# A change to a kernel

A Trainium2 kernel in Tile. Each change is traced through the code before it is run; then its result is given, and at the end why.

## The inputs

From the reference program:

~~~python
D_MODEL = 2048
BATCH = 1
SEQ = 256
DEPTH = 1
N_BRANCH = 4
BRANCH_W = D_MODEL // 4
FOX_HEADS = 8
FOX_HD = BRANCH_W // FOX_HEADS
Q_BLOCK = 128
CONV_W = BRANCH_W
CONV_K = 31
GLA_HEADS = 4
GLA_DK = BRANCH_W // 2
GLA_DV = BRANCH_W
GLA_HK = GLA_DK // GLA_HEADS
GLA_HV = GLA_DV // GLA_HEADS
GLA_RANK = 16
GLA_TEMP = 16.0
GLA_CHUNK = 16
POOL_GROUPS = 4
POOL_GW = BRANCH_W // POOL_GROUPS
POOL_WINDOWS = (2, 4, 8, 16)
D_FF = 5632
FFN_K = 3
EPS = 1e-6
IN_SIZES = (BRANCH_W, BRANCH_W, BRANCH_W, FOX_HEADS,
            2 * CONV_W,
            GLA_DK, GLA_DK, GLA_DV, GLA_RANK, GLA_DV,
            BRANCH_W,
            N_BRANCH * D_MODEL)
D_IN = sum(IN_SIZES)
kernel_name = "hybrid_fox_conformer_gla_pool_block"
_first_inputs = setup_inputs
_narrow_inputs = setup_inputs
~~~

The reference program's inputs, by name, type and shape:

~~~text
x: float32 [1, 256, 2048]
norm1_g: float32 [1, 2048]
w_in: float32 [1, 2048, 12824]
fox_fb: float32 [1, 8]
fox_qg: float32 [1, 64]
fox_kg: float32 [1, 64]
conv_dw: float32 [1, 31, 512]
conv_db: float32 [1, 512]
conv_ln_g: float32 [1, 512]
conv_ln_b: float32 [1, 512]
gla_wa: float32 [1, 16, 256]
gla_ba: float32 [1, 256]
gla_og: float32 [1, 512]
pool_w: float32 [1, 4, 128, 128]
pool_scale: float32 [1, 512]
gate_b: float32 [1, 8192]
w_branch: float32 [1, 4, 512, 2048]
w_out: float32 [1, 2048, 2048]
norm2_g: float32 [1, 2048]
ffn_up: float32 [1, 2048, 11264]
ffn_dw: float32 [1, 3, 11264]
ffn_db: float32 [1, 11264]
ffn_down: float32 [1, 5632, 2048]
~~~

## The kernel

This version passes the check below.

~~~python
from contextlib import ExitStack
import numpy as np
import concourse.bass as bass
import concourse.tile as tile
from concourse import mybir
from concourse._compat import with_exitstack
F32 = mybir.dt.float32
F32R = mybir.dt.float32r
U8 = mybir.dt.uint8
AF = mybir.ActivationFunctionType
ALU = mybir.AluOpType
AX = mybir.AxisListType
PSUM = bass.MemoryType.PSUM
P = 128
S = 256
NT = 2
D = 2048
KT = D // P
BW = 512
NB = 4
DFF = 5632
NPAIR = DFF // BW
FH, FD = 8, 64
GH = 4
CK = 31
EPS = 1e-6
C_FOX, W_FOX = 0, 1544
C_CZ = 1544
C_GQ, C_GK = 2568, 2824
C_GV, W_GLA = 3080, 1040
C_PZ = 4120
C_GT = 4632
LEVELS = (64, 32, 16, 8, 4, 2, 1)
NEG = -1e30
LOAD = 4 * BW
WR = 3
DOWN = (3, 3, 2, 3)
WINDOWS = (2, 4, 8, 16)
K_ID = 0
K_T = 128
K_TLO = K_T + 7 * 128
K_TUP = K_TLO + 128
K_M = K_TUP + 128
K_CB = K_M + 7 * 128
K_RC = K_CB + 256
K_SEL = K_RC + 64
K_MS = K_SEL + 1024
K_ALL = K_MS + 2
def shape_constants():
    c = np.zeros((P, K_ALL), np.float32)
    u = np.arange(P)[:, None]
    t = np.arange(P)[None, :]
    c[:, K_ID : K_ID + P] = u == t
    for i, h in enumerate(LEVELS):
        same = u // h == t // h
        up = (t // h) % 2 == 1
        c[:, K_T + i * P : K_T + (i + 1) * P] = same & np.where(up, u <= t, u > t)
        c[:, K_M + i * P : K_M + (i + 1) * P] = (u // (2 * h) == t // (2 * h)) & ((u // h) % 2 == 0) & up
    c[:, K_TLO : K_TLO + P] = u > t
    c[:, K_TUP : K_TUP + P] = u <= t
    c[:, K_CB + P : K_CB + 2 * P] = np.where(t <= u, 0.0, NEG)
    for g, w in enumerate(WINDOWS):
        c[:, K_RC + 16 * g : K_RC + 16 * (g + 1)] = 1.0 / np.minimum(np.arange(16) + 1, w)
    for h in range(FH):
        for r in (h, FH + h):
            r += 64 * (h % 2)
            c[r, K_SEL + h * P : K_SEL + (h + 1) * P] = 1.0
    for b in (0, 64):
        c[b : b + 8, K_MS + 1] = 1.0
        c[b + 8 : b + 16, K_MS] = 1.0
        c[b + 8 : b + 16, K_MS + 1] = -1.0
    return c
@with_exitstack
def layer(ctx, tc, a):
    nc = tc.nc
    V, A, T = nc.vector, nc.scalar, nc.tensor
    w_in = a["w_in"][0]
    w_out = a["w_out"][0]
    w_branch = a["w_branch"][0]
    ffn_up = a["ffn_up"][0]
    ffn_down = a["ffn_down"][0]
    cst = ctx.enter_context(tc.tile_pool(name="cst", bufs=1))
    wp = ctx.enter_context(tc.tile_pool(name="wp", bufs=3))
    ap_ = ctx.enter_context(tc.tile_pool(name="act", bufs=4))
    accp = ctx.enter_context(tc.tile_pool(name="accp", bufs=4, space=PSUM))
    tpp = ctx.enter_context(tc.tile_pool(name="tpp", bufs=2, space=PSUM))
    mxp = ctx.enter_context(tc.tile_pool(name="mxp", bufs=2, space=PSUM))
    ident = cst.tile([P, P], F32, name="ident")
    A.dma_start(out=ident, in_=a["consts"][:, K_ID : K_ID + P])
    ones = cst.tile([P, P], F32, name="ones")
    V.memset(ones, 1.0)
    vecT = cst.tile([P, 5, P], F32, name="vecT")
    bg = []
    credit = [0.0]
    def pump(ns):
        credit[0] += ns
        while bg and credit[0] > 0:
            try:
                credit[0] -= next(bg[0])
            except StopIteration:
                bg.pop(0)
        if not bg:
            credit[0] = 0.0
    later = []
    def step(ns):
        if later:
            later.pop(0)()
        else:
            pump(ns)
    def flush():
        while later:
            later.pop(0)()
    def drain():
        while bg:
            for _ in bg[0]:
                pass
            bg.pop(0)
        credit[0] = 0.0
    def wtile(name, dt, ks, n, size, bufs=None):
        w = wp.tile([P, size], dt, name=name, bufs=bufs)
        return w[:, : ks * n].rearrange("p (j n) -> p j n", j=ks)
    def units(src, c0, n, nk, ks, ahead):
        for k0 in range(0, nk, ks):
            if k0 % ahead == 0:
                m = min(ahead, nk - k0)
                raw = wtile("wr", F32, m, n, LOAD, WR)
                nc.sync.dma_start(
                    out=raw,
                    in_=src[k0 * P : (k0 + m) * P, c0 : c0 + n].rearrange("(j p) n -> p j n", p=P),
                )
            part = raw[:, k0 % ahead : k0 % ahead + ks]
            hi = wtile("wh", F32R, ks, n, 2 * BW)
            A.copy(out=hi, in_=part)
            lo = wtile("wl", F32R, ks, n, 2 * BW)
            V.tensor_tensor(out=lo, in0=part, in1=hi.bitcast(F32), op=ALU.subtract)
            yield k0, hi, lo
    def prod_tok(src, c0, n, stat, budget=1200.0, tail=False):
        nk = len(stat)
        acc = [accp.tile([P, 512], F32, name="acc") for _ in range(NT)]
        for k0, hi, lo in units(src, c0, n, nk, 2, LOAD // 512):
            for ts in ((0,), (1,)) if tail and k0 + 2 == nk else ((0, 1),):
                for j in range(2):
                    xh, xl = stat[k0 + j]
                    for t in ts:
                        s = slice(t * P, (t + 1) * P)
                        o = acc[t][:, :n]
                        T.matmul(o, xh[:, s], hi[:, j], start=(k0 + j == 0), stop=False)
                        T.matmul(o, xl[:, s], hi[:, j], start=False, stop=False)
                for j in range(2):
                    xh, _ = stat[k0 + j]
                    for t in ts:
                        s = slice(t * P, (t + 1) * P)
                        T.matmul(
                            acc[t][:, :n], xh[:, s], lo[:, j], start=False, stop=(k0 + j == nk - 1)
                        )
            step(budget)
        return acc
    def prod_feat(src, c0, stat, budget=1200.0, ahead=None):
        nk = len(stat)
        acc = [accp.tile([P, 512], F32, name="acc") for _ in range(2)]
        for k0, hi, lo in units(src, c0, 256, nk, 4, ahead or LOAD // 256):
            for j in range(4):
                xh, xl = stat[k0 + j]
                for f in range(2):
                    fs = slice(f * P, (f + 1) * P)
                    o = acc[f][:, :S]
                    T.matmul(o, hi[:, j, fs], xh, start=(k0 + j == 0), stop=False)
                    T.matmul(o, hi[:, j, fs], xl, start=False, stop=False)
            for j in range(4):
                xh, _ = stat[k0 + j]
                for f in range(2):
                    fs = slice(f * P, (f + 1) * P)
                    T.matmul(acc[f][:, :S], lo[:, j, fs], xh, start=False, stop=(k0 + j == nk - 1))
            step(budget)
        return [x[:, :S] for x in acc]
    def rsqrt(pool, ssq, n, scale, tag):
        v = pool.tile([P, n], F32, name=tag + "v", tag=tag + "v")
        V.tensor_scalar(v, ssq, scale, EPS, ALU.mult, ALU.add)
        r = pool.tile([P, n], F32, name=tag + "r", tag=tag + "r")
        A.activation(r, v, AF.Sqrt)
        V.reciprocal(out=r, in_=r)
        e = pool.tile([P, n], F32, name=tag + "e", tag=tag + "e")
        V.tensor_tensor(out=e, in0=v, in1=r, op=ALU.mult)
        V.tensor_tensor(out=e, in0=e, in1=r, op=ALU.mult)
        V.tensor_scalar(e, e, -0.5, 1.5, ALU.mult, ALU.add)
        V.tensor_tensor(out=r, in0=r, in1=e, op=ALU.mult)
        return r
    def split_out(hi, lo, src, scale=None):
        if scale is None:
            A.copy(out=hi, in_=src)
            V.tensor_tensor(out=lo, in0=src, in1=hi.bitcast(F32), op=ALU.subtract)
        else:
            A.activation(hi, src, AF.Identity, scale=scale)
            V.scalar_tensor_tensor(
                out=lo, in0=src, scalar=scale, in1=hi.bitcast(F32), op0=ALU.mult, op1=ALU.subtract
            )
    def act_tiles():
        return (
            ap_.tile([P, 4, S], F32R, name="ah", tag="ah"),
            ap_.tile([P, 4, S], F32R, name="al", tag="al"),
        )
    def transposed(get, scales=None, tiles=None):
        hi, lo = tiles or act_tiles()
        for b in range(2):
            pt = tpp.tile([P, 2, S], F32, name="pt")
            for i in range(2):
                for t in range(NT):
                    T.transpose(pt[:, i, t * P : (t + 1) * P], get(t, 2 * b + i), ident)
            if scales is None:
                split_out(hi[:, 2 * b : 2 * b + 2], lo[:, 2 * b : 2 * b + 2], pt)
            else:
                for i in range(2):
                    split_out(hi[:, 2 * b + i], lo[:, 2 * b + i], pt[:, i], scales[2 * b + i])
        return hi, lo
    def stationary(pairs):
        return [(hi[:, j], lo[:, j]) for hi, lo in pairs for j in range(4)]
    VEC = {}
    with ExitStack() as ph1:
        p1 = ph1.enter_context(tc.tile_pool(name="p1", bufs=1))
        gp = ph1.enter_context(tc.tile_pool(name="gp", bufs=5))
        op_ = ph1.enter_context(tc.tile_pool(name="op", bufs=2))
        rstd = cst.tile([P, NT], F32, name="rstd")
        rbc = cst.tile([P, S], F32, name="rbc")
        y = p1.tile([P, NT, D], F32, name="y")
        xin = a["x"][0].rearrange("(t p) d -> p t d", p=P)
        n1row = p1.tile([16, P], F32, name="n1row")
        A.dma_start(out=n1row, in_=a["norm1_g"][0].rearrange("(r c) -> r c", c=P))
        n1g = p1.tile([P, 16], F32, name="n1g")
        ssq = p1.tile([P, NT, 4], F32, name="ssq")
        hT = [act_tiles() for _ in range(4)]
        hS = stationary(hT)
        def make_h(q):
            qs = slice(q * BW, (q + 1) * BW)
            nc.sync.dma_start(out=y[:, :, qs], in_=xin[:, :, qs])
            if q == 0:
                pv = mxp.tile([P, 512], F32, name="mx")
                T.transpose(pv[:, :16], n1row, ident[:16, :16])
                V.tensor_copy(out=n1g, in_=pv[:, :16])
            transposed(
                lambda t, i: y[:, t, (4 * q + i) * P : (4 * q + i + 1) * P],
                [n1g[:, 4 * q + i : 4 * q + i + 1] for i in range(4)],
                hT[q],
            )
            for t in range(NT):
                sq = gp.tile([P, NT, BW], F32, name="gt")
                A.activation(sq[:, 0], y[:, t, qs], AF.Square, accum_out=ssq[:, t, q : q + 1])
        def make_rstd():
            s1 = p1.tile([P, NT], F32, name="ssq1")
            V.tensor_reduce(out=s1, in_=ssq, axis=AX.X, op=ALU.add)
            V.tensor_copy(out=rstd, in_=rsqrt(p1, s1, NT, 1.0 / D, "x"))
            for t in range(NT):
                rb = p1.tile([P, P], F32, name="rb")
                V.tensor_scalar(rb, ones, rstd[:, t : t + 1], None, ALU.mult)
                pb = mxp.tile([P, 512], F32, name="mx")
                T.matmul(pb[:, :P], rb, ident, start=True, stop=True)
                V.tensor_copy(out=rbc[:, t * P : (t + 1) * P], in_=pb[:, :P])
        def load_vectors(pool):
            vrow = pool.tile([P, 5, P], F32, name="vrow")
            def rows(name, src, tl, r0, r1):
                A.dma_start(out=vrow[r0:r1, tl, :], in_=src)
                VEC[name] = (tl, r0)
            rows("n2", a["norm2_g"][0].rearrange("(r c) -> r c", c=P), 0, 0, 16)
            rows("ps", a["pool_scale"][0].rearrange("(r c) -> r c", c=P), 0, 16, 20)
            rows("og", a["gla_og"][0].rearrange("(r c) -> r c", c=P), 0, 20, 24)
            rows("lg", a["conv_ln_g"][0].rearrange("(r c) -> r c", c=P), 0, 24, 28)
            rows("lb", a["conv_ln_b"][0].rearrange("(r c) -> r c", c=P), 0, 28, 32)
            rows("cb", a["conv_db"][0].rearrange("(r c) -> r c", c=P), 0, 32, 36)
            for r0, nm in ((36, "fox_qg"), (37, "fox_kg")):
                for i in range(2):
                    A.dma_start(out=vrow[r0 : r0 + 1, 0, i * FD : (i + 1) * FD], in_=a[nm])
            VEC["qg"], VEC["kg"] = (0, 36), (0, 37)
            rows("cw", a["conv_dw"][0].rearrange("k (r c) -> (k r) c", c=P), 1, 0, 124)
            fdw = a["ffn_dw"][0].rearrange("k (r c) -> (k r) c", c=P)
            A.dma_start(out=vrow[:, 2, :], in_=fdw[0:128])
            A.dma_start(out=vrow[:, 3, :], in_=fdw[128:256])
            A.dma_start(out=vrow[0:8, 4, :], in_=fdw[256:264])
            VEC["fw"] = (2, 0)
            rows("fb", a["ffn_db"][0].rearrange("(r c) -> r c", c=P), 4, 8, 96)
            for tl, n in ((0, 38), (1, 124), (2, 128), (3, 128), (4, 96)):
                pv = mxp.tile([P, 512], F32, name="mx")
                T.transpose(pv[:, :n], vrow[:n, tl, :], ident[:n, :n])
                V.tensor_copy(out=vecT[:, tl, :n], in_=pv[:, :n])
        def vec(name, i=0):
            tl, r0 = VEC[name]
            q = tl * P + r0 + i
            return vecT[:, q // P, q % P : q % P + 1]
        def o_tiles():
            return (
                op_.tile([P, 4, S], F32R, name="oh", tag="oh"),
                op_.tile([P, 4, S], F32R, name="ol", tag="ol"),
            )
        def z_tok(dst, c0, w, n):
            for b0 in range(0, w, n):
                m = min(n, w - b0)
                acc = prod_tok(w_in, c0 + b0, m, hS)
                for t in range(NT):
                    A.activation(
                        dst[:, t, b0 : b0 + m], acc[t][:, :m], AF.Identity, scale=rstd[:, t : t + 1]
                    )
        def z_feat(dst, c0, scale=None, ahead=None):
            acc = prod_feat(w_in, c0, hS, ahead=ahead)
            for f in range(2):
                if scale is None:
                    V.tensor_tensor(out=dst[f], in0=acc[f], in1=rbc, op=ALU.mult)
                else:
                    V.scalar_tensor_tensor(
                        out=dst[f], in0=acc[f], scalar=scale, in1=rbc, op0=ALU.mult, op1=ALU.mult
                    )
        def gates(n):
            out = []
            for d in range(4):
                bias = gp.tile([P, BW], F32, name="gb", tag="gb", bufs=3)
                col = n * D + d * BW
                nc.sync.dma_start(
                    out=bias, in_=a["gate_b"][0:1, col : col + BW].partition_broadcast(P)
                )
                acc = prod_tok(w_in, C_GT + col, BW, hS)
                g = gp.tile([P, NT, BW], F32, name="gt")
                for t in range(NT):
                    V.scalar_tensor_tensor(
                        out=g[:, t], in0=acc[t], scalar=rstd[:, t : t + 1], in1=bias,
                        op0=ALU.mult, op1=ALU.add,
                    )
                A.activation(g, g, AF.Sigmoid)
                out.append(g)
            return out
        def branch(n, g, oT, first=False, done=None):
            st = stationary([oT])
            for d in range(4):
                acc = prod_tok(w_branch[n], d * BW, BW, st)
                for t in range(NT):
                    yd = y[:, t, d * BW : (d + 1) * BW]
                    if first:
                        V.tensor_tensor(out=yd, in0=acc[t], in1=g[d][:, t], op=ALU.mult)
                    else:
                        V.tensor_tensor(out=g[d][:, t], in0=acc[t], in1=g[d][:, t], op=ALU.mult)
                        V.tensor_tensor(out=yd, in0=yd, in1=g[d][:, t], op=ALU.add)
                if done is not None:
                    done(d)
        def bcast(ap, dim, n):
            ap = ap.unsqueeze(dim)
            shape = list(ap.shape)
            shape[dim] = n
            return ap.to_broadcast(shape)
        def pool_branch(pp, pw, sA, oT):
            s0, s1 = sA
            sm = pp.tile([P, 4, S], F32, name="pmix")
            for g in range(4):
                src, dst = (s0, s1)
                for i in range(g + 1):
                    sh = 1 << i
                    V.tensor_tensor(
                        out=dst[:, 16:], in0=src[:, g, 16:] if i == 0 else src[:, 16:],
                        in1=src[:, g, 16 - sh : 16 + S - sh] if i == 0 else src[:, 16 - sh : 16 + S - sh],
                        op=ALU.add,
                    )
                    src, dst = dst, (s1 if dst is not s1 else pool_tmp)
                    yield 340
                V.tensor_tensor(
                    out=sm[:, g, 0:16], in0=src[:, 16:32], in1=rc[:, 16 * g : 16 * g + 16], op=ALU.mult
                )
                V.tensor_tensor(
                    out=sm[:, g, 0:16], in0=sm[:, g, 0:16], in1=s0[:, g, 16:32], op=ALU.subtract
                )
                V.scalar_tensor_tensor(
                    out=sm[:, g, 16:], in0=src[:, 32:], scalar=1.0 / WINDOWS[g], in1=s0[:, g, 32:],
                    op0=ALU.mult, op1=ALU.subtract,
                )
                yield 600
            for g in range(4):
                pm = mxp.tile([P, 512], F32, name="mx")
                T.matmul(pm[:, :S], pw[:, g], sm[:, g], start=True, stop=True)
                split_out(oT[0][:, g], oT[1][:, g], pm[:, :S], vec("ps", g))
                yield 340
        def conv_branch(pp, up, gt, oT):
            A.activation(gt, gt, AF.Sigmoid)
            V.tensor_tensor(out=up[:, :, CK - 1 :], in0=up[:, :, CK - 1 :], in1=gt, op=ALU.mult)
            yield 1100
            acc = pp.tile([P, 4, S], F32, name="cacc")
            for j in range(CK):
                for c in range(4):
                    if j == 0:
                        V.tensor_scalar(
                            acc[:, c], up[:, c, 0:S], vec("cw", c), vec("cb", c), ALU.mult, ALU.add
                        )
                    else:
                        V.scalar_tensor_tensor(
                            out=acc[:, c], in0=up[:, c, j : j + S], scalar=vec("cw", 4 * j + c),
                            in1=acc[:, c], op0=ALU.mult, op1=ALU.add,
                        )
                    yield 340
            nrm = pp.tile([P, NT, BW], F32, name="cnrm")
            for t in range(NT):
                pt = mxp.tile([P, 512], F32, name="mx")
                for c in range(4):
                    T.transpose(pt[:, c * P : (c + 1) * P], acc[:, c, t * P : (t + 1) * P], ident)
                st = pp.tile([P, 6], F32, name="cst6", bufs=2)
                V.bn_stats(out=st, in_=pt)
                mv = pp.tile([P, 2], F32, name="cmv", bufs=2)
                V.bn_aggr(out=mv, in_=st)
                r = rsqrt(pp, mv[:, 1:2], 1, 1.0, f"cv{t}")
                V.tensor_scalar(nrm[:, t], pt, mv[:, 0:1], r, ALU.subtract, ALU.mult)
                yield 2000
            for b in range(2):
                pt = mxp.tile([P, 512], F32, name="mx")
                ov = pp.tile([P, 2, S], F32, name="cov", bufs=2)
                for i in range(2):
                    c = 2 * b + i
                    for t in range(NT):
                        T.transpose(
                            pt[:, i * S + t * P : i * S + (t + 1) * P],
                            nrm[:, t, c * P : (c + 1) * P], ident,
                        )
                    A.activation(
                        ov[:, i], pt[:, i * S : (i + 1) * S], AF.Silu, bias=vec("lb", c), scale=vec("lg", c)
                    )
                split_out(oT[0][:, 2 * b : 2 * b + 2], oT[1][:, 2 * b : 2 * b + 2], ov)
                yield 700
        def logsig(pp, src, n, tag):
            e = pp.tile([P, n], F32, name=tag + "e")
            A.activation(e, src, AF.Abs)
            A.activation(e, e, AF.Exp, scale=-1.0)
            A.activation(e, e, AF.Ln, bias=1.0)
            return e
        def gla_branch(pp, zc, gqT, gkT, tms, msk, wab, oT):
            aug = pp.tile([32, S], F32, name="aug")
            V.memset(aug, 1.0)
            pa = mxp.tile([P, 512], F32, name="mx")
            for t in range(NT):
                T.transpose(pa[:16, t * P : (t + 1) * P], zc[:, t, 512:528], ident)
            V.tensor_copy(out=aug[0:16], in_=pa[:16, :S])
            lh = pp.tile([P, NT, 256], F32R, name="lh")
            ll = pp.tile([P, NT, 256], F32R, name="ll")
            pl = mxp.tile([P, 512], F32, name="mx")
            for t in range(NT):
                T.matmul(
                    pl[:, t * 256 : (t + 1) * 256], aug[0:17, t * P : (t + 1) * P], wab[0:17],
                    start=True, stop=True,
                )
            e = logsig(pp, pl, 512, "gl")
            la = pp.tile([P, 512], F32, name="la")
            V.tensor_scalar(la, pl, 0.0, 1.0 / 16.0, ALU.min, ALU.mult)
            V.scalar_tensor_tensor(
                out=la, in0=e, scalar=-1.0 / 16.0, in1=la, op0=ALU.mult, op1=ALU.add
            )
            split_out(lh.rearrange("p t d -> p (t d)"), ll.rearrange("p t d -> p (t d)"), la)
            yield 2500
            sr = pp.tile([P, NT, BW], F32, name="sr")
            A.activation(sr, zc[:, :, 528:1040], AF.Sigmoid)
            V.tensor_tensor(out=sr, in0=sr, in1=zc[:, :, 528:1040], op=ALU.mult)
            yield 1100
            go = pp.tile([P, NT, BW], F32, name="go")
            gss = pp.tile([P, NT * GH], F32, name="gss")
            X = pp.tile([P, 2, NT, 8, P], F32, name="gx")
            for dt in range(2):
                ds = slice(dt * P, (dt + 1) * P)
                for t in range(NT):
                    for b in range(2):
                        px = mxp.tile([P, 512], F32, name="mx")
                        if b == 0:
                            parts = ((px, tms[:, 0:512]),)
                        else:
                            parts = (
                                (px[:, 0:384], tms[:, 512:896]),
                                (px[:, 384:512], tms[:, 896 + t * P : 896 + (t + 1) * P]),
                            )
                        for o, m in parts:
                            T.matmul(o, lh[:, t, ds], m, start=True, stop=False)
                            T.matmul(o, ll[:, t, ds], m, start=False, stop=True)
                        A.activation(
                            X[:, dt, t, 4 * b : 4 * b + 4].rearrange("p l s -> p (l s)"), px, AF.Exp
                        )
                yield 300
            for li, h in enumerate(LEVELS):
                xv = X[:, :, :, li].rearrange("p d t (b u h) -> p (d t) b u h", u=2, h=h)
                for u_, src in ((1, gqT), (0, gkT)):
                    sv = src.rearrange("p d (t b u h) -> p (d t) b u h", t=NT, u=2, h=h)
                    V.tensor_tensor(
                        out=xv[:, :, :, u_], in0=xv[:, :, :, u_], in1=sv[:, :, :, u_], op=ALU.mult
                    )
                yield 700
            for t, src in ((0, gkT), (1, gqT)):
                V.tensor_tensor(
                    out=X[:, :, t, 7], in0=X[:, :, t, 7], in1=src[:, :, t * P : (t + 1) * P], op=ALU.mult
                )
            yield 700
            at = pp.tile([P, 2, 4, P], F32, name="at")
            ao = pp.tile([P, 2, 2, P], F32, name="ao")
            for li in (7, 0, 1, 2, 3, 4, 5, 6):
                for h in range(2):
                    hs = slice(h * 64, (h + 1) * 64)
                    ps = mxp.tile([P, 512], F32, name="mx")
                    for dt in range(2):
                        for t in range(NT):
                            q = 2 * dt + t
                            if li == 7:
                                l_, r_ = (x[hs, dt, t * P : (t + 1) * P] for x in (gkT, gqT))
                            else:
                                l_ = r_ = X[hs, dt, t, li]
                            T.matmul(ps[:, q * P : (q + 1) * P], l_, r_, start=True, stop=True)
                    pv_ = ps.rearrange("p (q s) -> p q s", q=4)
                    if li == 7:
                        V.tensor_tensor(out=at[:, h], in0=pv_, in1=bcast(ident, 1, 4), op=ALU.mult)
                    else:
                        V.copy_predicated(at[:, h], bcast(msk[:, li * P : (li + 1) * P], 1, 4), pv_)
                    yield 620
            for h in range(2):
                hs = slice(h * 64, (h + 1) * 64)
                ps = mxp.tile([P, 512], F32, name="mx")
                for dt in range(2):
                    T.matmul(
                        ps[:, dt * P : (dt + 1) * P], X[hs, dt, 0, 7], X[hs, dt, 1, 7], start=True, stop=True
                    )
                A.copy(out=ao[:, h], in_=ps[:, :256].rearrange("p (d s) -> p d s", d=2))
            for dt in range(2):
                po = mxp.tile([P, 512], F32, name="mx")
                for t in range(NT):
                    for h in range(2):
                        c = (2 * dt + h) * P
                        o = po[:, (2 * t + h) * P : (2 * t + h + 1) * P]
                        if t == 1:
                            T.matmul(o, ao[:, h, dt], zc[:, 0, c : c + P], start=True, stop=False)
                        T.matmul(o, at[:, h, 2 * dt + t], zc[:, t, c : c + P], start=(t == 0), stop=True)
                for t in range(NT):
                    for h in range(2):
                        q = GH * t + 2 * dt + h
                        A.activation(
                            go[:, t, (2 * dt + h) * P : (2 * dt + h + 1) * P],
                            po[:, (2 * t + h) * P : (2 * t + h + 1) * P],
                            AF.Square, accum_out=gss[:, q : q + 1],
                        )
                A.copy(
                    out=go[:, :, dt * 256 : (dt + 1) * 256], in_=po.rearrange("p (t c) -> p t c", t=NT)
                )
                yield 100
            r = rsqrt(pp, gss, NT * GH, 1.0 / P, "gr")
            for t in range(NT):
                gv = go[:, t].rearrange("p (h d) -> p h d", h=GH)
                V.tensor_tensor(
                    out=gv, in0=gv, in1=bcast(r[:, t * GH : (t + 1) * GH], 2, P), op=ALU.mult
                )
            V.tensor_tensor(out=go, in0=go, in1=sr, op=ALU.mult)
            yield 3000
            yield from o_transposed(go, oT, [vec("og", c) for c in range(4)])
        def o_transposed(src, oT, scales=None):
            for b in range(2):
                pt = mxp.tile([P, 512], F32, name="mx")
                for i in range(2):
                    for t in range(NT):
                        c = 2 * b + i
                        T.transpose(
                            pt[:, i * S + t * P : i * S + (t + 1) * P],
                            src[:, t, c * P : (c + 1) * P], ident,
                        )
                if scales is None:
                    split_out(
                        oT[0][:, 2 * b : 2 * b + 2], oT[1][:, 2 * b : 2 * b + 2],
                        pt.rearrange("p (i s) -> p i s", i=2),
                    )
                else:
                    for i in range(2):
                        c = 2 * b + i
                        split_out(oT[0][:, c], oT[1][:, c], pt[:, i * S : (i + 1) * S], scales[c])
                yield 700
        def fox_branch(pp, za, fb, sel, cb, msel, oT):
            rq = pp.tile([P, NT * 16], F32, name="fss")
            for t in range(NT):
                sq = pp.tile([P, 1024], F32, name="fsq")
                A.activation(sq, za[:, t, 0:1024], AF.Square)
                V.tensor_reduce(
                    out=rq[:, t * 16 : (t + 1) * 16], in_=sq.rearrange("p (h d) -> p h d", d=FD),
                    axis=AX.X, op=ALU.add,
                )
                yield 1200
            r = rsqrt(pp, rq, NT * 16, 1.0 / FD, "fr")
            for t in range(NT):
                zv = za[:, t, 0:1024].rearrange("p (h d) -> p h d", d=FD)
                V.tensor_tensor(
                    out=zv, in0=zv, in1=bcast(r[:, t * 16 : (t + 1) * 16], 2, FD), op=ALU.mult
                )
                yield 1200
            qs = pp.tile([P, 1], F32, name="fqs")
            V.tensor_scalar(qs, vec("qg"), vec("kg"), FD**-0.5, ALU.mult, ALU.mult)
            qkT = pp.tile([P, 4, 2, S], F32, name="fqk")
            for pr in range(4):
                pt = mxp.tile([P, 512], F32, name="mx")
                for i in range(2):
                    for t in range(NT):
                        T.transpose(
                            pt[:, i * S + t * P : i * S + (t + 1) * P],
                            za[:, t, i * 512 + pr * P : i * 512 + (pr + 1) * P], ident,
                        )
                A.activation(qkT[:, pr, 0], pt[:, 0:S], AF.Identity, scale=qs)
                V.tensor_copy(out=qkT[:, pr, 1], in_=pt[:, S : 2 * S])
                yield 340
            lf = pp.tile([P, NT, 8], F32, name="flf")
            for t in range(NT):
                V.tensor_tensor(out=lf[:, t], in0=za[:, t, 1536:1544], in1=fb, op=ALU.add)
            lff = lf.rearrange("p t h -> p (t h)")
            e = logsig(pp, lff, 16, "fl")
            V.tensor_scalar(lff, lff, 0.0, None, ALU.min)
            V.tensor_tensor(out=lff, in0=lff, in1=e, op=ALU.subtract)
            nlf = pp.tile([P, NT, P], F32, name="fnl")
            V.memset(nlf, 0.0)
            for i in (0, 8, 64, 72):
                V.tensor_scalar(nlf[:, :, i : i + 8], lf, -1.0, None, ALU.mult)
            yield 900
            pc = mxp.tile([P, 512], F32, name="mx")
            for t in range(NT):
                o = pc[:, 8 * t : 8 * t + 8]
                if t:
                    T.matmul(o, ones, lf[:, 0], start=True, stop=False)
                T.matmul(o, tri, lf[:, t], start=(t == 0), stop=True)
            ct = pp.tile([P, NT * 8], F32, name="fct")
            V.tensor_copy(out=ct, in_=pc[:, 0:16])
            pn = mxp.tile([P, 512], F32, name="mx")
            for t in range(NT):
                o = pn[:, t * P : (t + 1) * P]
                if t:
                    T.matmul(o, nlf[:, 0], ones, start=True, stop=False)
                T.matmul(o, nlf[:, t], tri, start=(t == 0), stop=True)
            ch = pp.tile([P, S], F32R, name="fch")
            V.tensor_copy(out=ch, in_=pn[:, :S])
            cm = pp.tile([P, S], F32, name="fcm")
            V.tensor_scalar(cm, ch.bitcast(F32), msel[:, 1:2], None, ALU.mult)
            cr = pp.tile([P, S], F32R, name="fcr")
            V.scalar_tensor_tensor(
                out=cr, in0=pn[:, :S], scalar=msel[:, 0:1], in1=cm, op0=ALU.mult, op1=ALU.add
            )
            yield 1200
            fo = pp.tile([P, NT, BW], F32, name="fo")
            for t in range(NT):
                w = P * (t + 1)
                for hf in range(2):
                    sc = pp.tile([P, 4, S], F32, name="fsc", bufs=2)
                    nh = 4 // (t + 1)
                    for h2 in range(t + 1):
                        ps = mxp.tile([P, 512], F32, name="mx")
                        for i in range(nh):
                            hl = h2 * nh + i
                            h = 2 * hl + hf
                            hs = slice(hf * 64, hf * 64 + 64)
                            o = ps[:, i * w : (i + 1) * w]
                            T.matmul(
                                o, qkT[hs, h // 2, 0, t * P : (t + 1) * P], qkT[hs, h // 2, 1, 0:w],
                                start=True, stop=False,
                            )
                            T.matmul(o, sel[hs, h], cr[hs, 0:w], start=False, stop=True)
                            V.scalar_tensor_tensor(
                                out=sc[:, hl, :w], in0=o, scalar=ct[:, 8 * t + h : 8 * t + h + 1],
                                in1=cb[:, S - w :], op0=ALU.add, op1=ALU.add,
                            )
                        yield 900
                    mx = pp.tile([P, 4], F32, name="fmx", bufs=2)
                    V.tensor_reduce(out=mx, in_=sc[:, :, :w], axis=AX.X, op=ALU.max)
                    V.tensor_scalar(mx, mx, -1.0, None, ALU.mult)
                    sm = pp.tile([P, 4], F32, name="fsm", bufs=2)
                    for hl in range(4):
                        A.activation(
                            sc[:, hl, :w], sc[:, hl, :w], AF.Exp, bias=mx[:, hl : hl + 1],
                            accum_out=sm[:, hl : hl + 1],
                        )
                    V.reciprocal(out=sm, in_=sm)
                    yield 700 * (t + 1)
                    pT = pp.tile([P, NT, 4, P], F32, name="fpT", bufs=2)
                    for s_ in range(t + 1):
                        pt = mxp.tile([P, 512], F32, name="mx")
                        for hl in range(4):
                            T.transpose(
                                pt[:, hl * P : (hl + 1) * P], sc[:, hl, s_ * P : (s_ + 1) * P], ident
                            )
                        A.copy(out=pT[:, s_].rearrange("p h t -> p (h t)"), in_=pt)
                    po = mxp.tile([P, 512], F32, name="mx")
                    for hl in range(4):
                        h = 2 * hl + hf
                        for s_ in range(t + 1):
                            T.matmul(
                                po[:, hl * FD : (hl + 1) * FD], pT[:, s_, hl],
                                za[:, s_, 1024 + h * FD : 1024 + (h + 1) * FD],
                                start=(s_ == 0), stop=(s_ == t),
                            )
                    V.tensor_tensor(
                        out=fo[:, t].rearrange("p (h u d) -> p h u d", u=2, d=FD)[:, :, hf],
                        in0=po[:, 0:256].rearrange("p (h d) -> p h d", d=FD),
                        in1=bcast(sm, 2, FD), op=ALU.mult,
                    )
                    yield 400
            yield from o_transposed(fo, oT)
        tri = cst.tile([P, P], F32, name="tri")
        A.dma_start(out=tri, in_=a["consts"][:, K_TUP : K_TUP + P])
        rc = cst.tile([P, 64], F32, name="rc")
        A.dma_start(out=rc, in_=a["consts"][:, K_RC : K_RC + 64])
        with tc.tile_pool(name="pDB", bufs=1) as pp:
            up = pp.tile([P, 4, CK - 1 + S], F32, name="up")
            V.memset(up[:, :, 0 : CK - 1], 0.0)
            gt = pp.tile([P, 4, S], F32, name="cgt")
            make_h(0)
            later += [lambda q=q: make_h(q) for q in range(1, 4)] + [make_rstd]
            later.append(lambda: load_vectors(pp))
            for b in range(2):
                z_feat(
                    [up[:, 2 * b + i, CK - 1 :] for i in range(2)], C_CZ + 256 * b, ahead=4 if b == 0 else None
                )
            for b in range(2):
                z_feat([gt[:, 2 * b + i] for i in range(2)], C_CZ + 512 + 256 * b)
            oB = o_tiles()
            bg.append(conv_branch(pp, up, gt, oB))
            pw = pp.tile([P, 4, P], F32, name="pw")
            A.dma_start(out=pw, in_=a["pool_w"][0].rearrange("g c d -> c g d"))
            s0 = pp.tile([P, 4, 16 + S], F32, name="s0")
            V.memset(s0[:, :, 0:16], 0.0)
            s1 = pp.tile([P, 16 + S], F32, name="s1")
            V.memset(s1[:, 0:16], 0.0)
            pool_tmp = pp.tile([P, 16 + S], F32, name="s2")
            V.memset(pool_tmp[:, 0:16], 0.0)
            for b in range(2):
                z_feat([s0[:, 2 * b + i, 16:] for i in range(2)], C_PZ + 256 * b)
            oD = o_tiles()
            bg.insert(0, pool_branch(pp, pw, (s0, s1), oD))
            g = gates(3)
            branch(3, g, oD, first=True)
            drain()
        with tc.tile_pool(name="pC", bufs=1) as pp:
            stg = pp.tile([P, 2, NT, 8, P], F32, name="gx").rearrange("p d t l s -> p (d t l s)")[:, : 16 * P]
            A.dma_start(out=stg, in_=a["consts"][:, K_T : K_T + 16 * P])
            tms = pp.tile([P, 9 * P], F32R, name="tms")
            A.copy(out=tms, in_=stg[:, : 9 * P])
            msk = pp.tile([P, 7 * P], U8, name="msk")
            A.copy(out=msk, in_=stg[:, 9 * P :])
            wab = pp.tile([32, 256], F32, name="wab")
            A.dma_start(out=wab[0:16], in_=a["gla_wa"][0])
            A.dma_start(out=wab[16:17], in_=a["gla_ba"])
            gqT = pp.tile([P, 2, S], F32, name="gqT")
            gkT = pp.tile([P, 2, S], F32, name="gkT")
            zc = pp.tile([P, NT, W_GLA], F32, name="zc")
            z_feat([gqT[:, i] for i in range(2)], C_GQ, scale=64**-0.5)
            z_feat([gkT[:, i] for i in range(2)], C_GK)
            z_tok(zc, C_GV, W_GLA, 348)
            oC = o_tiles()
            bg.append(gla_branch(pp, zc, gqT, gkT, tms, msk, wab, oC))
            g = gates(1)
            branch(1, g, oB)
            drain()
        with tc.tile_pool(name="pA", bufs=1) as pp:
            za = pp.tile([P, NT, W_FOX], F32, name="za")
            fb = pp.tile([P, 8], F32, name="fb")
            A.dma_start(out=fb, in_=a["fox_fb"].partition_broadcast(P))
            cb = pp.tile([P, S], F32, name="cb")
            A.dma_start(out=cb, in_=a["consts"][:, K_CB : K_CB + S])
            sst = pp.tile([P, 1024], F32, name="sst")
            A.dma_start(out=sst, in_=a["consts"][:, K_SEL : K_SEL + 1024])
            sel = pp.tile([P, 8, P], F32R, name="sel")
            A.copy(out=sel.rearrange("p h t -> p (h t)"), in_=sst)
            msel = pp.tile([P, 2], F32, name="msel")
            A.dma_start(out=msel, in_=a["consts"][:, K_MS : K_MS + 2])
            z_tok(za, C_FOX, W_FOX, 386)
            oA = o_tiles()
            bg.append(fox_branch(pp, za, fb, sel, cb, msel, oA))
            g = gates(2)
            branch(2, g, oC)
            g = gates(0)
            drain()
            yT = []
            branch(
                0, g, oA,
                done=lambda d: yT.append(
                    transposed(lambda t, i: y[:, t, (4 * d + i) * P : (4 * d + i + 1) * P])
                ),
            )
    p2 = ctx.enter_context(tc.tile_pool(name="p2", bufs=1))
    x2 = p2.tile([P, NT, D], F32, name="x2")
    nc.sync.dma_start(out=x2, in_=a["x"][0].rearrange("(t p) d -> p t d", p=P))
    yS = stationary(yT)
    hp = ctx.enter_context(tc.tile_pool(name="hp", bufs=4))
    h2S = []
    ss2 = p2.tile([P, NT, 4], F32, name="ss2")
    for d in range(4):
        acc = prod_tok(w_out, d * BW, BW, yS)
        for t in range(NT):
            xd = x2[:, t, d * BW : (d + 1) * BW]
            V.tensor_tensor(out=xd, in0=acc[t], in1=xd, op=ALU.add)
        hi = hp.tile([P, 4, S], F32R, name="h2h", tag="h2h")
        lo = hp.tile([P, 4, S], F32R, name="h2l", tag="h2l")
        for b in range(2):
            pt = tpp.tile([P, 2, S], F32, name="pt")
            for i in range(2):
                c = 4 * d + 2 * b + i
                for t in range(NT):
                    T.transpose(pt[:, i, t * P : (t + 1) * P], x2[:, t, c * P : (c + 1) * P], ident)
            for i in range(2):
                c = 4 * d + 2 * b + i
                split_out(hi[:, 2 * b + i], lo[:, 2 * b + i], pt[:, i], vec("n2", c))
        h2S += stationary([(hi, lo)])
        for t in range(NT):
            sq = p2.tile([P, BW], F32, name="sq2", bufs=2)
            A.activation(
                sq, x2[:, t, d * BW : (d + 1) * BW], AF.Square, accum_out=ss2[:, t, d : d + 1]
            )
    s2 = p2.tile([P, NT], F32, name="s2s")
    V.tensor_reduce(out=s2, in_=ss2, axis=AX.X, op=ALU.add)
    rstd2 = rsqrt(p2, s2, NT, 1.0 / D, "x2")
    up_ = ctx.enter_context(tc.tile_pool(name="fu", bufs=2))
    def half(pair, is_v, u):
        acc = prod_tok(ffn_up, (NPAIR if is_v else 0) * BW + pair * BW, BW, h2S)
        pu = up_.tile([P, NT, BW], F32, name="pu")
        for t in range(NT):
            A.activation(pu[:, t], acc[t], AF.Identity, scale=rstd2[:, t : t + 1])
        def conv(b):
            pt = tpp.tile([P, 2, S], F32, name="pt")
            for i in range(2):
                c = 2 * b + i
                for t in range(NT):
                    T.transpose(pt[:, i, t * P : (t + 1) * P], pu[:, t, c * P : (c + 1) * P], ident)
            for i in range(2):
                c = 2 * b + i
                ch = (NPAIR if is_v else 0) * 4 + pair * 4 + c
                A.activation(
                    u[:, c], pt[:, i], AF.Identity, bias=vec("fb", ch), scale=vec("fw", 2 * 88 + ch)
                )
                for sh, tap in ((1, 1), (2, 0)):
                    V.scalar_tensor_tensor(
                        out=u[:, c, sh:], in0=pt[:, i, : S - sh], scalar=vec("fw", tap * 88 + ch),
                        in1=u[:, c, sh:], op0=ALU.mult, op1=ALU.add,
                    )
                if not is_v:
                    A.activation(u[:, c], u[:, c], AF.Silu)
        later.extend([lambda: conv(0), lambda: conv(1)])
    def pair_up(pair):
        ua = up_.tile([P, 4, S], F32, name="ua")
        uv = up_.tile([P, 4, S], F32, name="uv")
        hi, lo = act_tiles()
        half(pair, False, ua)
        half(pair, True, uv)
        def glu():
            V.tensor_tensor(out=uv, in0=ua, in1=uv, op=ALU.mult)
            split_out(hi, lo, uv)
        later.append(glu)
        return hi, lo
    out = a["out"][0].rearrange("(t p) d -> p t d", p=P)
    def down(pairs, tiles, last):
        st = stationary(tiles)
        w = ffn_down[pairs[0] * BW : (pairs[-1] + 1) * BW]
        for d in range(4):
            ds = slice(d * BW, (d + 1) * BW)
            acc = prod_tok(w, d * BW, BW, st, tail=last and d == 3)
            for t in range(NT):
                V.tensor_tensor(out=x2[:, t, ds], in0=acc[t], in1=x2[:, t, ds], op=ALU.add)
                if last:
                    nc.sync.dma_start(out=out[:, t, ds], in_=x2[:, t, ds])
    pending = None
    p0 = 0
    for size in DOWN:
        pairs = list(range(p0, p0 + size))
        p0 += size
        tiles = []
        for i, pr in enumerate(pairs):
            tiles.append(pair_up(pr))
            if i == 0 and pending is not None:
                down(*pending, False)
        pending = (pairs, tiles)
    down(*pending, True)
_INS = [
    "x", "norm1_g", "w_in", "fox_fb", "fox_qg", "fox_kg", "conv_dw", "conv_db", "conv_ln_g", "conv_ln_b",
    "gla_wa", "gla_ba", "gla_og", "pool_w", "pool_scale", "gate_b", "w_branch", "w_out", "norm2_g",
    "ffn_up", "ffn_dw", "ffn_db", "ffn_down",
]
def kernel(**inputs):
    import concourse.bacc as bacc
    from concourse.bass_utils import run_bass_kernel_spmd
    nc = bacc.Bacc("TRN2", target_bir_lowering=False, num_devices=1)
    given = {n: np.ascontiguousarray(inputs[n]) for n in _INS}
    given["consts"] = shape_constants()
    arrays, args = {}, {}
    for n, v in given.items():
        arrays[f"in_{n}"] = v
        args[n] = nc.dram_tensor(f"in_{n}", v.shape, mybir.dt.from_np(v.dtype), kind="ExternalInput").ap()
    args["out"] = nc.dram_tensor("out", (1, S, D), F32, kind="ExternalOutput").ap()
    with tile.TileContext(nc) as tc:
        layer(tc, args)
    r = run_bass_kernel_spmd(nc, [arrays], core_ids=[0])
    return r.results[0]["out"]
~~~

## The check

Each version is built for the chip and then run in the instruction-level simulator with its race detector on. The run must end, and the outputs must be finite and agree with the reference within bounds. A version can fail by a data race, a semaphore race, a deadlock, NaN or inf, wrong values, a read of memory that it has not written, or a refusal by the build. The simulator fills memory that was never written with NaN and refuses most reads of bytes that still belong to an earlier tile. Tile gives a tile its slot at its first write; tiles of one tag take their slots in the order in which the code first writes them, while other ready work may be reordered; a deadlock over slots is found when the kernel is built.

## Change 1, to the kernel above

~~~diff
--- before.py
+++ after.py
@@ -104,12 +104,14 @@
     later = []
     def step(ns):
         if later:
-            later.pop(0)()
+            f = later.pop(0)
+            if f is not None:
+                f()
         else:
             pump(ns)
     def flush():
         while later:
-            later.pop(0)()
+            step(0)
     def drain():
         while bg:
             for _ in bg[0]:
@@ -119,25 +121,32 @@
     def wtile(name, dt, ks, n, size, bufs=None):
         w = wp.tile([P, size], dt, name=name, bufs=bufs)
         return w[:, : ks * n].rearrange("p (j n) -> p j n", j=ks)
-    def units(src, c0, n, nk, ks, ahead):
-        for k0 in range(0, nk, ks):
-            if k0 % ahead == 0:
-                m = min(ahead, nk - k0)
+    def units(src, c0, n, sizes, ahead):
+        k0 = have = 0
+        for i, ks in enumerate(sizes):
+            if k0 == have:
+                m = 0
+                for q in sizes[i:]:
+                    if m and m + q > ahead:
+                        break
+                    m += q
                 raw = wtile("wr", F32, m, n, LOAD, WR)
                 nc.sync.dma_start(
                     out=raw,
                     in_=src[k0 * P : (k0 + m) * P, c0 : c0 + n].rearrange("(j p) n -> p j n", p=P),
                 )
-            part = raw[:, k0 % ahead : k0 % ahead + ks]
+                base, have = k0, k0 + m
+            part = raw[:, k0 - base : k0 - base + ks]
             hi = wtile("wh", F32R, ks, n, 2 * BW)
             A.copy(out=hi, in_=part)
             lo = wtile("wl", F32R, ks, n, 2 * BW)
             V.tensor_tensor(out=lo, in0=part, in1=hi.bitcast(F32), op=ALU.subtract)
             yield k0, hi, lo
+            k0 += ks
     def prod_tok(src, c0, n, stat, budget=1200.0, tail=False):
         nk = len(stat)
         acc = [accp.tile([P, 512], F32, name="acc") for _ in range(NT)]
-        for k0, hi, lo in units(src, c0, n, nk, 2, LOAD // 512):
+        for k0, hi, lo in units(src, c0, n, [2] * (nk // 2), LOAD // 512):
             for ts in ((0,), (1,)) if tail and k0 + 2 == nk else ((0, 1),):
                 for j in range(2):
                     xh, xl = stat[k0 + j]
@@ -155,22 +164,22 @@
                         )
             step(budget)
         return acc
-    def prod_feat(src, c0, stat, budget=1200.0, ahead=None):
+    def prod_feat(src, c0, stat, acc=None, sizes=(4,) * 4, ahead=LOAD // 256, budget=1200.0):
         nk = len(stat)
-        acc = [accp.tile([P, 512], F32, name="acc") for _ in range(2)]
-        for k0, hi, lo in units(src, c0, 256, nk, 4, ahead or LOAD // 256):
-            for j in range(4):
+        acc = acc or [accp.tile([P, 512], F32, name="acc") for _ in range(2)]
+        for k0, hi, lo in units(src, c0, len(acc) * P, sizes, ahead):
+            nj = hi.shape[1]
+            for j in range(nj):
                 xh, xl = stat[k0 + j]
-                for f in range(2):
+                for f, o in enumerate(acc):
                     fs = slice(f * P, (f + 1) * P)
-                    o = acc[f][:, :S]
-                    T.matmul(o, hi[:, j, fs], xh, start=(k0 + j == 0), stop=False)
-                    T.matmul(o, hi[:, j, fs], xl, start=False, stop=False)
-            for j in range(4):
+                    T.matmul(o[:, :S], hi[:, j, fs], xh, start=(k0 + j == 0), stop=False)
+                    T.matmul(o[:, :S], hi[:, j, fs], xl, start=False, stop=False)
+            for j in range(nj):
                 xh, _ = stat[k0 + j]
-                for f in range(2):
+                for f, o in enumerate(acc):
                     fs = slice(f * P, (f + 1) * P)
-                    T.matmul(acc[f][:, :S], lo[:, j, fs], xh, start=False, stop=(k0 + j == nk - 1))
+                    T.matmul(o[:, :S], lo[:, j, fs], xh, start=False, stop=(k0 + j == nk - 1))
             step(budget)
         return [x[:, :S] for x in acc]
     def rsqrt(pool, ssq, n, scale, tag):
@@ -230,8 +239,8 @@
         hT = [act_tiles() for _ in range(4)]
         hS = stationary(hT)
         def make_h(q):
-            qs = slice(q * BW, (q + 1) * BW)
-            nc.sync.dma_start(out=y[:, :, qs], in_=xin[:, :, qs])
+            for qs in (slice(q * BW + i * 256, q * BW + (i + 1) * 256) for i in range(2)):
+                nc.sync.dma_start(out=y[:, :, qs], in_=xin[:, :, qs])
             if q == 0:
                 pv = mxp.tile([P, 512], F32, name="mx")
                 T.transpose(pv[:, :16], n1row, ident[:16, :16])
@@ -241,9 +250,12 @@
                 [n1g[:, 4 * q + i : 4 * q + i + 1] for i in range(4)],
                 hT[q],
             )
+        def make_ssq(q):
             for t in range(NT):
                 sq = gp.tile([P, NT, BW], F32, name="gt")
-                A.activation(sq[:, 0], y[:, t, qs], AF.Square, accum_out=ssq[:, t, q : q + 1])
+                A.activation(
+                    sq[:, 0], y[:, t, q * BW : (q + 1) * BW], AF.Square, accum_out=ssq[:, t, q : q + 1]
+                )
         def make_rstd():
             s1 = p1.tile([P, NT], F32, name="ssq1")
             V.tensor_reduce(out=s1, in_=ssq, axis=AX.X, op=ALU.add)
@@ -251,9 +263,9 @@
             for t in range(NT):
                 rb = p1.tile([P, P], F32, name="rb")
                 V.tensor_scalar(rb, ones, rstd[:, t : t + 1], None, ALU.mult)
-                pb = mxp.tile([P, 512], F32, name="mx")
-                T.matmul(pb[:, :P], rb, ident, start=True, stop=True)
-                V.tensor_copy(out=rbc[:, t * P : (t + 1) * P], in_=pb[:, :P])
+                pb = tpp.tile([P, 2, S], F32, name="pt")
+                T.matmul(pb[:, 0, :P], rb, ident, start=True, stop=True)
+                V.tensor_copy(out=rbc[:, t * P : (t + 1) * P], in_=pb[:, 0, :P])
         def load_vectors(pool):
             vrow = pool.tile([P, 5, P], F32, name="vrow")
             def rows(name, src, tl, r0, r1):
@@ -297,15 +309,16 @@
                     A.activation(
                         dst[:, t, b0 : b0 + m], acc[t][:, :m], AF.Identity, scale=rstd[:, t : t + 1]
                     )
-        def z_feat(dst, c0, scale=None, ahead=None):
-            acc = prod_feat(w_in, c0, hS, ahead=ahead)
-            for f in range(2):
+        def z_evac(dst, acc, scale=None):
+            for o, p in zip(dst, acc):
                 if scale is None:
-                    V.tensor_tensor(out=dst[f], in0=acc[f], in1=rbc, op=ALU.mult)
+                    V.tensor_tensor(out=o, in0=p, in1=rbc, op=ALU.mult)
                 else:
                     V.scalar_tensor_tensor(
-                        out=dst[f], in0=acc[f], scalar=scale, in1=rbc, op0=ALU.mult, op1=ALU.mult
-                    )
+                        out=o, in0=p, scalar=scale, in1=rbc, op0=ALU.mult, op1=ALU.mult
+                    )
+        def z_feat(dst, c0, scale=None):
+            z_evac(dst, prod_feat(w_in, c0, hS), scale)
         def gates(n):
             out = []
             for d in range(4):
@@ -695,12 +708,15 @@
             V.memset(up[:, :, 0 : CK - 1], 0.0)
             gt = pp.tile([P, 4, S], F32, name="cgt")
             make_h(0)
-            later += [lambda q=q: make_h(q) for q in range(1, 4)] + [make_rstd]
+            later += [lambda: make_h(1), None, lambda: make_h(2), None, lambda: make_h(3)]
+            acc = prod_feat(
+                w_in, C_CZ, hS, [p.tile([P, 512], F32, name=n) for p, n in ((accp, "acc"), (mxp, "mx")) for _ in range(2)],
+                sizes=(1, 1) + (2,) * 7, ahead=2,
+            )
+            flush()
+            later += [lambda q=q: make_ssq(q) for q in range(4)] + [make_rstd]
+            later.append(lambda: z_evac([up[:, c, CK - 1 :] for c in range(4)], acc))
             later.append(lambda: load_vectors(pp))
-            for b in range(2):
-                z_feat(
-                    [up[:, 2 * b + i, CK - 1 :] for i in range(2)], C_CZ + 256 * b, ahead=4 if b == 0 else None
-                )
             for b in range(2):
                 z_feat([gt[:, 2 * b + i] for i in range(2)], C_CZ + 512 + 256 * b)
             oB = o_tiles()
~~~

### Trace

1. The hunks in order.
   - `step` / `flush`: `step` tolerates a `None` entry; `flush` now calls `step(0)`.
   - `units`: takes `sizes` in place of `nk, ks`, groups sizes up to `ahead` per load; touches tags `wr`, `wh`, `wl`.
   - `prod_tok`: passes `[2] * (nk // 2)`.
   - `prod_feat`: accepts `acc`, `sizes`, `ahead`; column width is `len(acc) * P`.
   - `make_h`: loads y in two 256-column DMAs; the Square work moves to `make_ssq(q)`.
   - `make_rstd`: PSUM tile moves from `mx` to `pt`.
   - `z_feat`: split into `prod_feat` and `z_evac`; `z_evac` reads `rbc`.
   - phase pDB: one four-accumulator product (two `acc`, two `mx`), a `flush`, then a new `later` list of seven entries before the two `gt` products.

2. `units` with `sizes=(1, 1) + (2,) * 7`, `ahead=2`, n = 512. At i=0, k0=have=0: m becomes 1, then 2, then 2+2 > 2 breaks; `wr` holds 2*512 = 1024 of 2048 floats, base 0, have 2. The part is `raw[:, 0:1]`, then at k0=1 `raw[:, 1:2]`. At k0=2 a new load of 2 is made. A middle trip, k0=8: base 8, part 0:2. Last, k0=14: m=2, rows 14*128 to 16*128 = 2048. `wh` and `wl` hold 2*512 = 1024 = 2*BW. The sizes sum to 16, so `stop` falls at k = 15. Indexing is sound.

3. Same generator, old callers. `prod_feat` default: sizes 4,4,4,4, ahead 2048//256 = 8, loads of 8 at k0=0 and 8, each 8*256 = 2048. `prod_tok`: ahead 4, sizes of 2; nk is 16, 4, 8 or 12, so every load is 4 blocks. These match the former loads.

4. Are the columns of the fused product right? `len(acc) * P` = 512 columns from C_CZ = 1544, up to 2056, which are the four 128-feature blocks formerly fetched as 256 + 256. Block f goes to `acc[f]`, and `z_evac([up[:, c, CK - 1 :] for c in range(4)], acc)` pairs them by c. Right.

5. Does hT arrive before use in the fused product? The list is make_h(1), None, make_h(2), None, make_h(3). Unit k=0 runs, then make_h(1). Unit k=1, then None. Unit k=2,3, then make_h(2). Unit k=4,5 uses hT[1], written after unit 0. Then None. Unit k=6,7, then make_h(3). Unit k=8,9 uses hT[2], present; k=12..15 uses hT[3], present. The nine steps outlast the five entries; the remaining steps call `pump` with an empty `bg`, which resets the credit. `flush()` finds nothing left.

6. Are the two `mx` slots held across another `mx` tile? make_h(0) writes `pv` and copies it out before the product begins, so it releases. make_h(1..3) uses `pt`. make_ssq uses no PSUM. make_rstd now uses `pt`, precisely because both `mx` slots are still held. load_vectors, which needs `mx`, is queued after the evacuation. No `mx` writer precedes the release in code order. Each accumulator has its own bank, so a `start=True` cannot clear another group's bits: the Trainium skill's PSUM page limits the clear to one 2 KiB bank on the quadrants written.

7. The second `later` list, against the steps that consume it. Entries: make_ssq(0), make_ssq(1), make_ssq(2), make_ssq(3), make_rstd, the z_evac of `up`, load_vectors. That is seven. The loop `z_feat([gt[:, 2 * b + i] for i in range(2)], C_CZ + 512 + 256 * b)` calls `prod_feat(w_in, c0, hS)` with four units, hence four `step` calls per trip.

8. By hand for b=0. After unit k0=0: make_ssq(0). After k0=4: make_ssq(1). After k0=8: make_ssq(2). After k0=12: make_ssq(3). `prod_feat` returns. `later` still holds make_rstd, z_evac, load_vectors. `z_feat` then calls `z_evac(dst, ..., scale)` at once with scale None, issuing `V.tensor_tensor(out=o, in0=p, in1=rbc, op=ALU.mult)`.

9. Who has written `rbc` by then? `rbc = cst.tile([P, S], F32, name="rbc")` only names it. Its one writer is `V.tensor_copy(out=rbc[:, t * P : (t + 1) * P], in_=pb[:, 0, :P])` inside make_rstd, run from the first step of b=1. Could an earlier call have run it? `flush()` comes before the new list is filled, and no call to make_rstd stands elsewhere. In the former code the list was three make_h and make_rstd, four entries for the four steps of the first z_feat, so `rbc` was written just before that first read; moving the squares into four separate entries pushes make_rstd to fifth place.

10. Does dependency tracking repair the order? Tile derives read-after-write edges from earlier accesses in traced order. The read for gt[:, 0] and gt[:, 1] is traced before any write, so no producer edge exists; the later write becomes a write after a read. `rbc` sits in a bufs=1 tag of its own and has no slot until its first write. So the multiply reads bytes never written: either the reference to an unplaced tile is refused there, or the simulator's NaN enters gt[:, 0:2] and then Sigmoid. The first event is the unwritten read.

11. Remaining: `acc` slots. The fused product holds 2 of 4, b=0 takes the other 2 and frees them through its z_evac, b=1 then needs 2 before the `up` evacuation. From a free pool it takes the pair just released; no wait on the `up` evacuation is needed. That release does not depend on make_rstd in the traced edges.

12. Remaining: `make_ssq` reads y before branch(3, first=True) overwrites it, since load_vectors and everything else pops within the b=1 steps (make_rstd, z_evac, load_vectors, then `pump` on an empty `bg`). The lambda's `acc` is the pDB-level name, not rebound before it runs. make_h's two half DMAs cover 2*256 = 512 columns.

13. Weighing. The one fault is certain on every schedule: the first `gt` evacuation multiplies by `rbc` before make_rstd is issued. NaN in the output would only be its consequence, and a slot complaint at build is another possible face of it. The forecast is a read of memory never written.

Verdict before the run: it reads memory that it has not written, or goes out of bounds (chance of passing: 3 in 100).

### Result

The version read memory that it had not written, or went out of bounds.

~~~text
RuntimeError: Attempt to read data for sbuf tensor rbc_88 (id: 10) accessed memory that's uninitialized
~~~

## Trying a fix

Steps 8 to 10 found it: the message's `rbc_88` is the `rbc` that the first `gt` evacuation reads before `make_rstd`. A repair must issue `make_rstd` within the first product's four steps; joining it to `make_ssq(3)` keeps the split squares and the fused product.

~~~diff
--- before.py
+++ after.py
@@ -715,5 +715,6 @@
             )
             flush()
-            later += [lambda q=q: make_ssq(q) for q in range(4)] + [make_rstd]
+            later += [lambda q=q: make_ssq(q) for q in range(3)]
+            later.append(lambda: (make_ssq(3), make_rstd()))
             later.append(lambda: z_evac([up[:, c, CK - 1 :] for c in range(4)], acc))
             later.append(lambda: load_vectors(pp))
~~~

Four entries now meet four steps, so all squares and both halves of `rbc` are traced before the first `gt` evacuation. The `up` evacuation and `load_vectors` fall in the second product, still in that order, so the held `mx` slots are freed before the vector transposes. `make_rstd` uses `pt`, and the second product takes the `acc` pair the first released. The patch adds no tile; a second fault hidden by the first is the small remaining risk. Chance of passing: 93 in 100.

The patched version passed the check.

The run confirms that the patched order removes the unwritten read; the patched version was not run on a chip. The patch cures the fault. It gives up the separate queue entry for the last squares, which now share one with `make_rstd`. "must issue `make_rstd` within the first product's four steps" is too strong: a call just before the `gt` loop, after all four `make_ssq`, would also serve. "Four entries" are the first four of six.

## Why change 1 failed

Tile derives its edges from accesses in code order, so a read issued before the operand's first write gets nothing to wait for.

In the passing kernel the squares sat inside `make_h`, so `make_rstd` was the fourth entry and ran at the fourth step, just ahead of the read.

A chip would be harmed too (not run): the multiply would take whatever bytes lay there into `gt`.

The trace in hindsight. The forecast was right. Steps 7 to 9 decided it, by counting the entries against the `step` calls and finding the one writer.

Step 9 has a false count: it says of the former list "three make_h and make_rstd, four entries". It held five, because `later.append(lambda: load_vectors(pp))` followed; `make_rstd` was still the fourth, so the argument stands.

Step 10 left open whether the build would refuse an unplaced tile or NaN would travel on. Its "either" and "or" both missed: by the message the read itself was refused as a read of uninitialized memory, so no NaN went on into `gt`. The patched version passed, so no second fault lay behind the first in this check.

To carry over. When work is split into more entries of a queue that is popped once per loop unit, count the pops before each reader that runs outside the queue, and check that the entry writing its operand falls within that count.
